# A change to a kernel

A Trainium2 kernel in raw Bass. Each change is traced through the code before it is run; then its result is given, and at the end why.

## The inputs

From the reference program:

~~~python
D_MODEL = 1024
BATCH = 1
SEQ = 512
DEPTH = 1
HEAD_DIM = 128
HEADS_PER_GROUP = 4
DILATION_GROUPS = ((128, 1), (512, 4), (2048, 16))
N_GROUPS = 3
ATT_WIDTH = HEADS_PER_GROUP * HEAD_DIM
QKV_WIDTH = N_GROUPS * ATT_WIDTH
BAND_BLOCK = 128
LRU_WIDTH = D_MODEL
LRU_BLOCKS = 16
LRU_BLOCK_DIM = LRU_WIDTH // LRU_BLOCKS
CONV_WIDTH = 4
LRU_C = 8.0
N_BRANCHES = 2
NORM_EPS = 1e-6
NEG_INF = -1e30
SPLIT_SIZES = (QKV_WIDTH, QKV_WIDTH, QKV_WIDTH, ATT_WIDTH, LRU_WIDTH, LRU_WIDTH, N_BRANCHES * D_MODEL)
IN_WIDTH = 3 * QKV_WIDTH + ATT_WIDTH + 2 * LRU_WIDTH + N_BRANCHES * D_MODEL
DEPTH_2 = 2
GRID_W = 64
CTX_LEN = 256
D_MIX = D_MODEL
N_MIXERS = 4
GROUP_W = D_MIX // N_MIXERS
N_PARTS = 10
D_IN = N_PARTS * GROUP_W
CONV_A_K = 31
DIFF_HEADS = 4
DIFF_DQK = GROUP_W // (2 * DIFF_HEADS)
DIFF_DV = 2 * DIFF_DQK
ROPE_HALF = DIFF_DQK // 2
ROPE_BASE = 10000.0
Q_BLOCK = 128
CHUNK = 128
SG_GROUPS = 4
SG_DIM = GROUP_W // SG_GROUPS
CONV_D_K = 3
D_FF = 4 * D_MODEL
def setup_inputs(seed=0):
    out = dict(first_inputs(seed))
    for name, value in second_inputs(seed + 1).items():
        if name != "x":
            out[name + "_2"] = value
    return out
def setup_inputs(seed=0):
    import zlib
    import numpy as np
    out = dict(_drawn_inputs(seed))
    spreads = {}
    factors = {'b_mod': 3.873,
     'g_pre': 3.011,
     'conv_b': 6.335,
     'b_rg': 60.387,
     'b_ig': 48.782,
     'g_post': 3.747,
     'conv_a_b_2': 8.0,
     'ln_a_g_2': 7.551,
     'ln_a_b_2': 64.0,
     'lam_q1_2': 4.619,
     'lam_k1_2': 6.512,
     'lam_q2_2': 8.0,
     'lam_k2_2': 8.0,
     'subln_g_2': 7.421,
     'sg_ln_g_2': 8.0,
     'sg_ln_b_2': 64.0,
     'sg_b_2': 7.877,
     'norm2_g_2': 4.059}
    for name, (base, spread) in spreads.items():
        noise = np.random.default_rng([zlib.crc32(name.encode()), seed]).standard_normal(out[name].shape)
        drawn = base * np.exp(spread * noise) if base else spread * noise
        out[name] = __import__('jax').numpy.asarray(drawn.astype(out[name].dtype))
    for name, factor in factors.items():
        out[name] = (out[name] * factor).astype(out[name].dtype)
    return out
~~~

## The kernel

This version passes the check below. Parts that the changes do not touch are left out, as marked.

~~~python
import math
from contextlib import ExitStack
import numpy as np
import concourse.bass as bass
from concourse import mybir
F32 = mybir.dt.float32
F32R = mybir.dt.float32r
ACT = mybir.ActivationFunctionType
ALU = mybir.AluOpType
AX_X = mybir.AxisListType.X
P = 128
D = 1024
KT = D // P
T = 512
# ... lines 15 to 19 left out
CW = 256
WF = KT * CW
L2 = 2
GW = 256
TAPS_A = 31
FF = 4096
NFB = FF // D
XPA = TX + 60
XPD = TX + 4
CONV_STEPS = 2 * TAPS_A
# ... lines 30 to 36 stand in the diff
C_MRG = C_GL + N_GL
C_PB = C_MRG + N_MRG
C_ATT = C_PB + N_PB
C_PA = C_ATT + 2 * N_ATT
C_WO = C_PA + N_PA
C_L = C_WO + N_WO
N_WIN, N_WOUT, N_FF = 10, 4, 8 * NFB
HANDED = (C_GL + 1, C_MRG + N_MRG + 1, C_ATT + 1)
N_L = N_WIN + N_WOUT + N_FF
N_CHUNKS = C_L + L2 * N_L
M1, M2 = 3 * KT, 6 * KT
# ... lines 48 to 67 stand in the diff
            take(C_L + N_WIN + N_WOUT + 8 * b + m_, 2 if m_ < 4 else 1)
    assert t == N_MV
    return slots
MV_SLOTS = mv_slots()
# ... lines 72 to 77 left out
VOFF, NV = {}, 0
for _n, _k in VECS:
    VOFF[_n] = (NV, _k)
    NV += _k
class Plan:
    def __init__(self, l):
        self.per = 5 if l == 0 else 4
        self.units = 4 * self.per
        self.cut = 3 * self.per
        self.u0 = 20 * l
        self.a, self.b = (6, 68) if l == 0 else (6, 65)
        self.v_t = 1
        self.mean, self.sums, self.spread, self.turn, self.mix = (53, 56, 57, 60, 62) if l == 0 else (44, 49, 52, 56, 59)
# ... lines 91 to 101 left out
class Map:
    def __init__(self, nc, base):
        self.nc, self.base = nc, ceil32(base)
    def at(self, name, shape, kb, dt=F32):
        n = 4
        for s in shape[1:]:
            n *= s
        assert self.base + int(kb * 1024) + n <= self.nc.sbuf_usable_end, name
        return self.nc.alloc_sbuf_tensor_at(name, list(shape), dt, offset=self.base + int(kb * 1024))
class Chain:
    def __init__(self, eng, sem):
        self.eng, self.sem, self.n = eng, sem, 0
    def link(self, ins):
        ins.then_inc(self.sem, 1)
# ... lines 116 to 130 stand in the diff
            sem(f"{name}_{x}") for x in ("scaled", "high", "shifted", "low"))
def tile(ap, i):
    return ap[:, bass.ds(i, 1), :].rearrange("p o t -> p (o t)")
def build(nc, wst, mst, cbt, vec, xin, cin, gst, cst, msk, rop, row, sgw, sgb, out):
    with ExitStack() as ctx:
# ... lines 136 to 147 stand in the diff
        mvc = m.at("mvc", [P, 2 * M2], 86.0625)
        consts = m.at("consts", [P, 4 * P], 86.5)
        ident, ones, perm = consts[:, 0:P], consts[:, P:2 * P], consts[:, 2 * P:3 * P]
        avg = consts[:, 3 * P:4 * P]
        small = m.at("small", [P, 512], 88.5)
        mask = m.at("mask", [P, 772], 90.5)
        hxh = m.at("hxh", [P, KT, T], 96, F32R)
        hxl = m.at("hxl", [P, KT, T], 112, F32R)
        def vcol(name, j=0, n=None):
            o, k = VOFF[name]
            return vecs[:, o + j:o + (k if n is None else j + n)]
        cols = [0]
        def scol(n):
# ... lines 161 to 168 stand in the diff
        sdx, rsx, sdq, rsq, epsc = scol(4), scol(4), scol(2), scol(2), scol(1)
        nmx, lsum, rsum = scol(2), scol(2), scol(2)
        mod2_0 = cols[0]
# ... lines 172 to 178 left out
        banks = ctx.enter_context(nc.psum_tensor("banks", [P, 8, 512], F32))
        acc = banks[:, 0:4, :].rearrange("p (c b) t -> p c (b t)", c=2)
        aux = banks[:, 4:8, :]
# ... lines 182 to 185 left out
        score = flat[:, 2560:4096]
        y_att = [flat[:, 2048 + 1024 * c:2048 + 1024 * c + TX] for c in range(2)]
# ... lines 188 to 193 stand in the diff
        gates = m.at("gates", [P, 2 * KT, T], 128)
        gate_a = gates[:, 0:KT, :]
        mv_sb = m.at("mv_sb", [P, D], 156)
        mix = gates[:, KT:2 * KT, :]
        uc = m.at("uc", [P, KT, T], 160)
# ... lines 199 to 202 left out
        r_, i_, tau, a_, z_, x_ = (lr[:, k, :] for k in range(6))
        wgate = m.at("wgate", [P, 2, 2 * P], 76)
        qkvg = m.at("qkvg", [P, 2 * N_ATT, T], 160)
        att = m.at("att", [P, 4, T], 76)
        vn = m.at("vn", [P, 12, P], 200)
        s_sb = m.at("s_sb", [P, 2, 768], 48)
        pt = m.at("pt", [P, 2, 768], 54)
        ath = m.at("ath", [P, 4, T], 160, F32R)
        atl = m.at("atl", [P, 4, T], 168, F32R)
        o32 = m.at("o32", [P, KT, T], 176)
        nsq = m.at("nsq", [P, KT, T], 160)
        nt_ = m.at("nt_", [P, 2, T], 192)
# ... lines 215 to 250 left out
        fxl = m.at("fxl", [P, KT, T], 160, F32R)
        fch = m.at("fch", [P, KT, TC], 176, F32R)
# ... lines 253 to 259 stand in the diff
        mv_loaded = [sem(f"mv_loaded{s}") for s in range(MV_RING)]
        mv_used, mv_half = sem("mv_used"), sem("mv_half")
        ld_c1, ld_c2 = sem("ld_c1"), sem("ld_c2")
        acc_ready = [sem(f"acc_ready{c}") for c in range(2)]
        acc_free = [sem(f"acc_free{c}") for c in range(2)]
        silu_c = sem("silu_c")
        mod_cols = sem("mod_cols")
        dve_step = sem("dve_step")
        qk_dram = [nc.dram_tensor(f"qk_parts{l}", (4, 2, P, TX), F32, kind="Internal").ap() for l in range(L2)]
        x_dram = [nc.dram_tensor(f"x_kept{l}", (P, KT, T), F32, kind="Internal").ap() for l in range(L2)]
        qk_kept = [sem(f"qk_kept{b}") for b in range(2)]
        x_kept = sem("x_kept")
        stacked = [sem(f"stacked{b}") for b in range(2)]
        x_back = [sem(f"x_back{b}") for b in range(2)]
        SX = Side(sem, "x_norm", T, aux[:, 3, 0:4], aux[:, 1, 0:T], sdx, rsx, ntx)
        SC = Side(sem, "c_norm", TC, aux[:, 0, 0:2], aux[:, 2, 0:TC], sdq, rsq, ntc)
        eps_set, coefs = sem("eps_set"), sem("coefs")
        ctx_part, x_part, ctx_free, x_free = (sem(x) for x in ("ctx_part", "x_part", "ctx_free", "x_free"))
        u_tap0 = sem("u_tap0")
        g_loaded = [sem(f"g_loaded{s}") for s in range(2)]
# ... lines 280 to 282 left out
        at_vt, at_vn, at_s, at_m, at_nm, at_e, at_p, at_t, at_pt, at_o, at_out = (
            sem(f"at_{x}") for x in ("vt", "vn", "s", "m", "nm", "e", "p", "t", "pt", "o", "out"))
# ... lines 285 to 288 left out
        ld_ctx, ld_vec = sem("ld_ctx"), sem("ld_vec")
# ... lines 290 to 295 left out
        m_mean, m_cen, m_sq, m_st, m_sd, m_rs, m_bc, m_t, m_fin, gelus = (
            sem(f"ln_{x}") for x in ("mean", "cen", "sq", "st", "sd", "rs", "bc", "t", "fin", "gelu"))
# ... lines 298 to 300 left out
        q_s, q_m, q_e, q_w, q_t, q_pt, q_o, q_on = (
            sem(f"diff_{x}") for x in ("s", "m", "e", "w", "t", "pt", "o", "on"))
        o_sq, o_var, o_sd, o_n, o_t = (sem(f"sub_{x}") for x in ("sq", "var", "sd", "n", "t"))
        sg_added = sem("sg_added")
# ... lines 305 to 311 stand in the diff
            n_ff.append(Norm(SX, True))
            c_mix.append(Norm(SC, True))
# ... lines 314 to 317 left out
        def attend(pe, hp):
            base = 8 * hp
            for c in range(2):
                pe.wait_ge(acc_free[c], C_ATT + (hp + 1) * N_ATT)
# ... lines 322 to 369 left out
        def attend_act(act, hp):
            base = 8 * hp
            def exps(u):
                act.wait_ge(at_nm, u + 1)
                act.activation(s_sb[:, u % 2, :], s_sb[:, u % 2, :], ACT.Exp, bias=nmx[:, u % 2:u % 2 + 1],
                               accum_out=lsum[:, u % 2:u % 2 + 1]).then_inc(at_e, 1)
# ... lines 376 to 422 left out
        def layer(pe, l, gemm, norm_sums, norm_spread, wait_low, weights, step):
# ... lines 424 to 426 left out
            nj = 6 if l == 0 else 4
# ... lines 428 to 444 left out
            def scores(v):
                h, j = v // p.per, v % p.per
                st = stack[h % 2]
# ... lines 448 to 671 left out
        def layer_act(act, l, split, norm_square, norm_root, norm_high, mod_shift):
# ... lines 673 to 760 left out
            def scaled(v):
# ... lines 762 to 764 left out
                for e in range(1 if j < 4 else 2):
                    ins = act.activation(onat[:, j + e, 64 * h:64 * h + 64], vals[:, 64 * e:64 * e + 64], ACT.Identity,
                                         scale=drs[:, z + 2 * e:z + 2 * e + 1])
# ... lines 768 to 923 left out
            if l == 0:
# ... lines 925 to 931 stand in the diff
                for k in range(KT):
                    norm_high(SX, n_mix[1], hxh, k, mod_shift(0, k, 0))
# ... lines 934 to 939 left out
        def layer_dve(dve, link, l, split, norm_inverse, norm_scale, modulate, modulation, coefficients):
# ... lines 941 to 943 left out
            nj = wx // P
# ... lines 945 to 958 left out
            def rotate(b):
                src, scale = qk[b], (QSCALE, 1.0)[b]
# ... lines 961 to 975 left out
            def conv(count):
                for _ in range(min(count, CONV_STEPS - taps[0])):
                    tap, c = taps[0] // 2, taps[0] % 2
# ... lines 979 to 982 left out
                    else:
                        dve.wait_ge(conv_step, CONV_STEPS * l + taps[0] - 1)
                        ins = dve.scalar_tensor_tensor(aconv[:, c, 0:wc], gpad[:, c, tap:tap + wc], w,
# ... lines 986 to 988 left out
            for j in range(5):
                n = base + j
                if j == 1:
                    dve.wait_ge(pads, l + 1)
                    for c in range(2):
                        dve.wait_ge(acc_free[c], n + 1)
                        for o, d, w in ((0, 15, T), (T, T + 45, TC))[:2 if two else 1]:
                            ins = dve.tensor_tensor(gpad[:, c, d:d + w], av[:, c, o:o + w], sigt[:, c, o:o + w], ALU.mult)
# ... lines 997 to 1160 left out
            def residual(t, c, part, segs, done):
                for z in segs:
# ... lines 1163 to 1165 left out
                    ins = dve.scalar_tensor_tensor(x_, acc[:, c, o:o + w], small[:, bass.ds(2 * t + g0, 1)], x_,
# ... lines 1167 to 1199 left out
            def ff(b, end=False):
                for i in range(2):
                    for s in range(2):
                        n = 8 * b + (base + 2 * i + s)
                        for c in range(2):
# ... lines 1205 to 1211 left out
                            ins = dve.tensor_tensor(fxl[:, t, :], fsq[:, c, 0:T], fxh[:, t, :].bitcast(F32), ALU.subtract)
                            if two:
                                ins = dve.tensor_tensor(fcl[:, t, :], fsq[:, c, T:TX], fch[:, t, :].bitcast(F32),
# ... lines 1215 to 1218 left out
                for i in range(4):
# ... lines 1220 to 1240 left out
                    if end and two and i == 2:
                        ff_modulation(b, 7)
                        dve.wait_ge(mv_used, N_MV)
            for b in range(NFB):
                ff(b, end=(b == NFB - 1))
        @block.sync
        def _(sync):
# ... lines 1248 to 1263 stand in the diff
                else:
                    sync.wait_ge(x_done, KT)
                sync.dma_start(x_dram[l], xT[:]).then_inc(x_kept, 16)
# ... lines 1267 to 1289 left out
            def bring_back(l, part):
# ... lines 1291 to 1293 left out
                sync.dma_start(xT[:, k, :], x_dram[l][:, k, :]).then_inc(x_back[part], 16)
                if part and l == 0:
                    sync.dma_start(cT[:], cin).then_inc(x_back[1], 16)
            for n in range(N_CHUNKS):
                if n == C_L + N_WIN + N_WOUT:
                    sync.wait_ge(y_lo, KT)
                    sync.dma_start(rows[:], row[1]).then_inc(ld_rows[1], 16)
                    sync.dma_start(rope[:], rop).then_inc(ld_rope[1], 16)
                l, j = divmod(n - C_L, N_L)
                if l >= 0 and j == 0:
# ... lines 1304 to 1310 stand in the diff
                if l >= 0 and j == 3:
                    keep_qk(l, 1)
# ... lines 1313 to 1317 left out
            for k in range(KT):
                sync.wait_ge(x_done, KT + k + 1)
                sync.dma_start(out[:, k, :], xT[:, k, :]).then_inc(stored, 16)
            sync.wait_ge(stored, 16 * KT)
        @block.gpsimd
        def _(pool):
# ... lines 1324 to 1330 stand in the diff
                    pool.wait_ge(SC.shifted, KT * q.m + k + 1)
                    pool.tensor_tensor(hcl[:, k, :], ntc[:, k % 3, :], hch[:, k, :].bitcast(F32), ALU.subtract
                                       ).then_inc(SC.low, 1)
# ... lines 1334 to 1340 stand in the diff
            pool.wait_ge(atl_done, 4)
            pool.dma_start(cT[:], cin).then_inc(ld_ctx, 16)
            add_square(SX, n_post, nsq, 1)
# ... lines 1344 to 1367 left out
        def _(pe):
            def gemm(n, s, rhs, first=False, ready=None, between={}, order=tuple(range(KT)), at=None):
                weights(n)
                steps = [(k, c) for k in order for c in range(2)] if ready else \
                    [(k, c) for c in range(2) for k in order]
                for k, c in steps:
# ... lines 1374 to 1387 stand in the diff
                pe.wait_ge(d.squared, KT * (q.i + 1))
                for j in range(d.nj):
                    last = pe.matmul(d.st[:, j:j + 1], sq[:, slot, j * P:(j + 1) * P], ones[:, 0:1], start=False,
                                     stop=True, skip_group_check=True)
                last.then_inc(d.summed, 1)
# ... lines 1393 to 1396 left out
                                     start=True, stop=True)
                last.then_inc(d.spread, 1)
# ... lines 1399 to 1409 stand in the diff
                        last = pe.matmul(o, w[:, k, c, :], r[part][:, k, :],
                                         start=(k == order[0] and w is wh and part == 0),
# ... lines 1412 to 1422 stand in the diff
                    pe.wait_ge(lru_ri, 2 * j)
                for g in range(2):
                    last = pe.matmul(aux[:, 1 + g, :], wgate[:, j % 2, g * P:(g + 1) * P], tile(uc, j),
# ... lines 1426 to 1428 left out
            for j in range(N_PB):
                gemm(C_PB + j, j % 2, [(bh, bl, 0, T)], at=own_bank,
                     ready=None if j else lambda k: pe.wait_ge(lru_lo, k + 1))
            for hp in range(2):
# ... lines 1433 to 1445 stand in the diff
                    if c < 2:
                        pe.wait_ge(acc_free[c], n)
# ... lines 1448 to 1454 left out
                    last.then_inc(pa_ready if c < 2 else acc_ready[c % 2], 1)
# ... lines 1456 to 1477 left out
            for l in range(L2):
                layer(pe, l, gemm, norm_sums, norm_spread, wait_low, weights, step)
            norm_sums(SX, n_fin, nsqf)
            norm_spread(SX, n_fin)
# ... lines 1482 to 1500 stand in the diff
                act.wait_ge(d.summed, q.i + 1)
                act.activation(d.sd, d.st, ACT.Sqrt, bias=epsc, scale=1.0 / D).then_inc(d.rooted, 1)
            def norm_high(d, q, hi, k, shift):
                act.wait_ge(d.scaled, KT * q.m + k + 1)
                act.activation(hi[:, k, :], d.nt[:, k % 3, :], ACT.Identity, bias=shift).then_inc(d.high, 1)
                if d is SC:
                    act.wait_ge(d.high, KT * q.m + k + 1)
                    act.activation(d.nt[:, k % 3, :], d.nt[:, k % 3, :], ACT.Identity, bias=shift).then_inc(d.shifted, 1)
# ... lines 1509 to 1542 stand in the diff
                    for c in range(2):
                        act.wait_ge(acc_ready[c], 2 * i + s + C_GL + 1)
                        act.activation(tile(sg, 4 * i + 2 * s + c), own_bank(s, c), ACT.Silu
# ... lines 1546 to 1548 left out
            def merged(j):
                for c in range(2):
                    act.wait_ge(acc_ready[c], C_MRG + j + 1)
                    if j == N_MRG - 1:
                        act.wait_ge(mv_used, MV_SLOTS[C_MRG - 1][-1] + 1)
# ... lines 1554 to 1628 left out
            for l in range(L2):
                layer_act(act, l, split, norm_square, norm_root, norm_high, mod_shift)
        @block.vector
        def _(dve):
# ... lines 1633 to 1648 stand in the diff
                        if t > M1:
                            dve.wait_ge(mv_half, t - M1)
                        dve.scalar_tensor_tensor(out, w, 1.0, c2[:, 0], ALU.mult, ALU.mult,
                                                 accum_out=mvc[:, col:col + 1]).then_inc(mv_half, 1)
                        dve.scalar_tensor_tensor(w, w, 1.0, c2[:, 1], ALU.mult, ALU.mult,
                                                 accum_out=mvc[:, col + 1:col + 2]).then_inc(mv_used, 1)
            def norm_inverse(d, q):
                dve.wait_ge(d.rooted, q.i + 1)
                dve.reciprocal(d.rs, d.sd).then_inc(d.inverted, 1)
            def norm_scale(d, q, src, k, scale):
                if k == 0:
                    dve.wait_ge(d.spread, q.i + 1)
                if k >= 3:
                    dve.wait_ge(d.low, KT * q.m + k - 2)
                dve.scalar_tensor_tensor(d.nt[:, k % 3, :], src[:, k, :], scale, d.bc, ALU.mult, ALU.mult
                                         ).then_inc(d.scaled, 1)
            def norm_low(d, q, hi, lo, k, shift):
                dve.wait_ge(d.high, KT * q.m + k + 1)
                dve.scalar_tensor_tensor(lo[:, k, :], d.nt[:, k % 3, :], shift, hi[:, k, :].bitcast(F32),
                                         ALU.add, ALU.subtract).then_inc(d.low, 1)
# ... lines 1669 to 1679 left out
            def coefficients(l):
                link(dve.tensor_tensor(mod2, mvc[:], vcol(f"ada_b{l}"), ALU.add))
                for i, g in enumerate(("n1g", "n2g")):
                    o = 2 * KT * (3 * i + 1)
# ... lines 1684 to 1696 stand in the diff
            link(dve.tensor_tensor(l_z, l_z, l_e, ALU.mult))
            link(dve.tensor_tensor(l_z2, l_z, l_z, ALU.mult))
            link(dve.tensor_scalar(l_q, l_z2, 1.0 / 19, None, ALU.mult))
            for d in range(17, 1, -2):
                link(dve.scalar_tensor_tensor(l_q, l_q, 1.0 / d, l_z2, ALU.add, ALU.mult))
            link(dve.scalar_tensor_tensor(l_q, l_q, 1.0, l_z, ALU.add, ALU.mult))
# ... lines 1703 to 1744 stand in the diff
                dve.wait_ge(lru_ta, 2 * j + 2)
                link(dve.tensor_tensor(z_, a_, a_, ALU.mult))
                dve.scalar_tensor_tensor(z_, z_, 1.0, tau, ALU.add, ALU.mult).then_inc(lru_z, 1)
# ... lines 1748 to 1753 left out
                dve.tensor_tensor(tile(bl, j), x_, tile(bh, j).bitcast(F32), ALU.subtract).then_inc(lru_lo, 1)
            split(C_MRG + N_MRG + 1)
            for i in range(0, N_PB // 2):
                for s in range(2):
                    for c in range(2):
                        dve.wait_ge(acc_ready[c], 2 * i + s + C_PB + 1)
                        g = tile(gates, 4 * i + (KT + 2 * s + c))
                        dve.tensor_tensor(g, own_bank(s, c), g, ALU.mult).then_inc(acc_free[c], 1)
                    split(2 * i + s + C_PB + 2)
                    modulation(MV_SLOTS[2 * i + s + C_PB])
            for hp in range(2):
                n0 = C_ATT + hp * N_ATT
                for i in range(0, N_ATT // 2 - 1):
                    for s in range(2):
                        n = 2 * i + s + n0
# ... lines 1769 to 1784 stand in the diff
                dve.tensor_tensor(atl[:, k, :], att[:, k, :], ath[:, k, :].bitcast(F32), ALU.subtract
                                  ).then_inc(atl_done, 1)
            for j in range(N_PA):
                for c in range(4):
                    t = 4 * j + c
                    dve.wait_ge(pa_ready if c < 2 else acc_ready[c % 2], 2 * j + c + 1 if c < 2 else C_PA + j + 1)
                    ins = dve.tensor_tensor(nt_[:, t % 2, :], acc[:, c % 2, 0:T], gate_a[:, t, :], ALU.mult)
                    ins.then_inc(pa_free if c < 2 else acc_free[c % 2], 1)
                    dve.wait_ge(pa_free if c < 2 else acc_free[c % 2], 2 * j + c + 1 if c < 2 else C_PA + j + 1)
                    dve.tensor_tensor(mix[:, t, :], mix[:, t, :], nt_[:, t % 2, :], ALU.add).then_inc(mix_done, 1)
# ... lines 1795 to 1798 left out
            for j in range(N_WO):
                n = C_WO + j
                for c in range(2):
                    dve.wait_ge(SX.squared, KT * n_post.i + 2 * j + c + 1)
# ... lines 1803 to 1806 left out
                if j == 1:
                    norm_inverse(SC, c_mix[0])
                if j == 2:
                    modulate(SC, c_mix[0], cT, hch, hcl, 0, 1, turns=range(4, KT + 1))
            norm_inverse(SX, n_post)
            dve.wait_ge(SX.spread, n_post.i + 1)
            for k in range(KT + 1):
                if k < KT:
                    if k > 1:
                        dve.wait_ge(x_done, k - 1)
                    dve.scalar_tensor_tensor(nt_[:, k % 2, :], o32[:, k, :], r1[:, k:k + 1], SX.bc, ALU.mult, ALU.mult
# ... lines 1818 to 1839 left out
def layout(inp):
# ... lines 1841 to 1844 left out
    for hp in range(2):
# ... lines 1846 to 1862 left out
    cbt = [np.broadcast_to(r, (P, D)) for r in (inp["c"][0], inp["c_2"][0], inp["c_ctx_2"])]
# ... lines 1864 to 1879 left out
    gst = np.zeros((KT, P, 2, P), np.float32)
# ... lines 1881 to 1897 left out
def tables():
    ident = np.eye(P, dtype=np.float32)
    ones = np.ones((P, P), np.float32)
# ... lines 1901 to 1904 left out
    cst = np.concatenate([ident, ones, perm, np.full((P, P), 1.0 / GW, np.float32)], 1)
# ... lines 1906 to 1911 left out
    msk = np.concatenate([band, np.zeros((P, 1)), g1, g2], 1).astype(np.float32)
# ... lines 1913 to 1933 left out
~~~

## The check

Each version is built for the chip and then run in the instruction-level simulator with its race detector on. The run must end, and the outputs must be finite and agree with the reference within bounds. A version can fail by a data race, a semaphore race, a deadlock, NaN or inf, wrong values, a read of memory that it has not written, or a refusal by the build. The simulator fills memory that was never written with NaN and refuses most reads of bytes that still belong to an earlier tile.

## Change 1, to the kernel above

~~~diff
--- before.py
+++ after.py
@@ -30,7 +30,6 @@
 QSCALE = 32 ** -0.5
 W_IN_ORDER = (0, 1, 2, 3, 4, 6, 5, 8, 9, 7)
 Y_ORDER = (4, 5, 6, 7, 0, 1, 2, 3)
-N_SMALL = 3 * 16
 N_U, N_GL, N_MRG, N_PB, N_ATT, N_PA, N_WO = 4, 4, 8, 4, 10, 2, 4
 C_U = 0
 C_GL = C_U + N_U
@@ -48,20 +47,25 @@
 N_MV = M1 + L2 * M2
 MV_RING = 3
 W_RING = 3
+N_FIRST = 3
+def w_place(n):
+    return n if n < 5 else n % W_RING
+def mv_tile(t):
+    return t // 2 + (0 if t % 2 else KT) if t < 2 * KT else t
 def mv_slots():
     slots, t = {}, 2 * KT
     def take(n, count):
         nonlocal t
         slots[n] = range(t, t + count)
         t += count
-    for n in range(C_U, C_U + N_U):
-        take(n, 2)
     for n in range(C_GL, C_GL + N_GL):
         take(n, 3)
     for n in range(C_PB, C_PB + N_PB):
         take(n, 3)
     for n in range(C_ATT, C_ATT + N_ATT - 2):
         take(n, 3)
+    for n in range(C_ATT + N_ATT, C_ATT + 2 * N_ATT - 2):
+        take(n, 1)
     assert t == M1 + M2
     for b in range(NFB):
         for m_ in range(8):
@@ -116,15 +120,16 @@
         self.n += 1
         self.eng.wait_ge(self.sem, self.n)
 class Norm:
-    def __init__(self, side, modulates):
-        self.i, self.m = side.norms, side.modulating
+    def __init__(self, side, modulates, added=True):
+        self.i, self.m, self.a = side.norms, side.modulating, (KT - 2) * side.adding
         side.norms += 1
         side.modulating += modulates
+        side.adding += added
 class Side:
     def __init__(self, sem, name, w, st, bc, sd, rs, nt):
         self.w, self.nj = w, w // P
         self.st, self.bc, self.sd, self.rs, self.nt = st, bc, sd, rs, nt
-        self.norms = self.modulating = 0
+        self.norms = self.modulating = self.adding = 0
         self.squared, self.added, self.summed, self.rooted, self.inverted, self.spread = (
             sem(f"{name}_{x}") for x in ("squared", "added", "summed", "rooted", "inverted", "spread"))
         self.scaled, self.high, self.shifted, self.low = (
@@ -136,12 +141,15 @@
         m = Map(nc, nc.sbuf_base)
         def sem(name):
             return ctx.enter_context(nc.semaphore(name))
-        raw = [m.at(f"raw{s}", [P, WF], 8 * s) for s in range(W_RING)]
-        wlo = [m.at(f"wlo{s}", [P, WF], 8 * s, F32R) for s in range(W_RING)]
-        whi = [m.at(f"whi{s}", [P, WF], 24 + 8 * s, F32R) for s in range(2)]
+        raw_f = m.at("raw_f", [P, N_FIRST, WF], 0)
+        wlo_f = m.at("wlo_f", [P, N_FIRST, WF], 0, F32R)
+        whi_f = m.at("whi_f", [P, N_FIRST, WF], 24, F32R)
+        raw = [raw_f[:, s, :] for s in range(N_FIRST)] + [m.at(f"raw{s}", [P, WF], kb) for s, kb in ((3, 136), (4, 184))]
+        wlo = [wlo_f[:, s, :] for s in range(N_FIRST)] + [m.at(f"wlo{s}", [P, WF], kb, F32R) for s, kb in ((3, 136), (4, 184))]
+        whi = [whi_f[:, s, :] for s in range(N_FIRST)] + [m.at("whi3", [P, WF], 144, F32R)]
         c2b = m.at("c2b", [P, 2, D], 40)
         mvr = m.at("mvr", [P, MV_RING, D], 48)
-        c1b = m.at("c1b", [P, D], 176)
+        c1b = m.at("c1b", [P, D], 200)
         xT = m.at("xT", [P, KT, T], 60)
         cT = m.at("cT", [P, KT, TC], 76)
         vecs = m.at("vecs", [P, NV], 84)
@@ -161,8 +169,7 @@
             cols[0] += n
             return small[:, cols[0] - n:cols[0]]
         mod1 = scol(24)
-        a1, r1 = scol(8), scol(8)
-        sp0 = cols[0]
+        a1, a1_0, r1 = scol(8), scol(8), scol(8)
         sp, nsp = scol(8), scol(8)
         l_abs, l_e, l_z, l_z2, l_q, l_m = (scol(8) for _ in range(6))
         varc, sdc, rsc = scol(8), scol(8), scol(8)
@@ -188,6 +195,8 @@
         mv_ps = aux[:, 1:3, :].rearrange("p a b -> p (a b)")
         ps_st = aux[:, 3, 0:16]
         def own_bank(n, c):
+            if n in (2, 3):
+                return aux[:, 2 * c + n - 2, :]
             return acc[:, c, T * (n % 2):T * (n % 2) + T]
         auxf = aux.rearrange("p a b -> p (a b)")
         bcast = aux[:, 1:3, :].rearrange("p a b -> p (a b)")
@@ -253,7 +262,11 @@
         fcl = m.at("fcl", [P, KT, TC], 184, F32R)
         relu = m.at("relu", [P, 2, TX], 192)
         fsq = m.at("fsq", [P, 2, TX], 198)
-        ld_small = sem("ld_small")
+        ld_const, ld_mask = sem("ld_const"), sem("ld_mask")
+        ld_x = [sem(f"ld_x{i}") for i in range(2)]
+        w_first = [sem(f"w_first{k}") for k in range(4)]
+        first_hi, first_lo = sem("first_hi"), sem("first_lo")
+        w_next = [sem(f"w_next{s}") for s in range(2)]
         w_loaded = [sem(f"w_loaded{s}") for s in range(W_RING)]
         w_hi = sem("w_hi")
         w_lo = sem("w_lo")
@@ -305,7 +318,7 @@
         f_relu, f_hi, f_sq, f_lo = (sem(f"ff_{x}") for x in ("relu", "hi", "sq", "lo"))
         qk_hi, qk_lo = sem("qk_hi"), sem("qk_lo")
         stored = sem("stored")
-        n_pre, n_post = Norm(SX, True), Norm(SX, False)
+        n_pre, n_post = Norm(SX, True, added=False), Norm(SX, False)
         n_mix, n_ff, c_mix, c_ff = [], [], [], []
         for l in range(L2):
             n_mix.append(Norm(SX, True))
@@ -925,7 +938,7 @@
                 for c in range(2):
                     act.wait_ge(x_free, c + 1)
                     if c:
-                        act.wait_ge(SX.added, (KT - 2) * n_mix[1].i + 1)
+                        act.wait_ge(SX.added, n_mix[1].a + 1)
                     act.activation(nsq3[:, 1 if c else KT - 2, :], xT[:, KT - 2 + c, :], ACT.Square).then_inc(SX.squared, 1)
                 norm_root(SX, n_mix[1])
                 act.wait_ge(coefs, 3)
@@ -1248,16 +1261,26 @@
             def load_mv(t):
                 if t >= MV_RING:
                     sync.wait_ge(mv_used, t - MV_RING + 1)
-                sync.dma_start(mvr[:, t % MV_RING, :], mst[t]).then_inc(mv_loaded[t % MV_RING], 16)
+                sync.dma_start(mvr[:, t % MV_RING, :], mst[mv_tile(t)]).then_inc(mv_loaded[t % MV_RING], 16)
             def load_w(n):
-                if n >= W_RING:
-                    sync.wait_ge(acc_ready[1], n - W_RING + 1)
+                sync.wait_ge(acc_ready[1], n - W_RING + 1)
                 sync.dma_start(raw[n % W_RING][:], wst[n]).then_inc(w_loaded[n % W_RING], 16)
             for t in range(2 * KT):
                 load_mv(t)
-                if t in (7, 11):
-                    load_w(t // 4 - 1)
-            load_w(2)
+                if t % 2:
+                    if t > 8:
+                        sync.wait_ge(first_hi, t // 2 - 3)
+                    f = slice(CW * (t // 2), CW * (t // 2) + CW)
+                    sync.dma_start(raw_f[:, :, f], wst[0:N_FIRST, :, f].rearrange("n p f -> p n f")).then_inc(w_first[t // 2 % 4], 16)
+            for n in (N_FIRST, N_FIRST + 1):
+                sync.dma_start(raw[n][:], wst[n]).then_inc(w_next[n - N_FIRST], 16)
+            sync.wait_ge(acc_ready[1], N_FIRST)
+            sync.dma_start(raw[5 % W_RING][:], wst[5]).then_inc(w_loaded[5 % W_RING], 16)
+            for v in range(2):
+                sync.dma_start(c2b[:, v, :], cbt[1 + v]).then_inc(ld_c2, 16)
+            for j in range(2):
+                sync.dma_start(wgate[:, j, :], gst[j]).then_inc(g_loaded[j], 16)
+            sync.dma_start(mask[:], msk).then_inc(ld_mask, 16)
             def keep_x(l):
                 if l:
                     sync.wait_ge(x_free, 2)
@@ -1304,7 +1327,7 @@
                     keep_x(l)
                 for t in MV_SLOTS.get(n, ()):
                     load_mv(t)
-                if n + W_RING < N_CHUNKS:
+                if 5 < n + W_RING < N_CHUNKS:
                     load_w(n + W_RING)
                 if l >= 0 and j == 2:
                     keep_qk(l, 0)
@@ -1324,7 +1347,7 @@
             def add_square(d, q, sq, k):
                 pool.wait_ge(d.squared, KT * q.i + k + 1)
                 if k > 1:
-                    pool.wait_ge(d.added, (KT - 2) * q.i + k - 1)
+                    pool.wait_ge(d.added, q.a + k - 1)
                 pool.tensor_tensor(sq[:, 0, :], sq[:, 0, :], sq[:, k, :], ALU.add).then_inc(d.added, 1)
             def context_low(q, turns=range(KT)):
                 for k in turns:
@@ -1334,7 +1357,6 @@
             def add_squares(d, q, sq):
                 for k in range(1, KT - 1):
                     add_square(d, q, sq, k)
-            add_squares(SX, n_pre, nsq)
             pool.wait_ge(at_out, 16)
             pool.dma_start(rope[:], rop).then_inc(ld_rope[0], 16)
             pool.dma_start(rows[:], row[0]).then_inc(ld_rows[0], 16)
@@ -1374,14 +1396,14 @@
                     if (c, k) in between:
                         between[c, k]()
                     if k == order[0] and not first:
-                        pe.wait_ge(acc_free[c], n if at is None or n in HANDED else n - 1)
+                        pe.wait_ge(acc_free[c], n if at is None or n in HANDED else n - 3 if n < 6 else n - 1)
                     if ready and c == 0:
                         ready(k)
                     last = step(n, s, k, c, rhs, order, at and (lambda r: at(n, c)))
                     if k == order[-1]:
                         last.then_inc(acc_ready[c], 1)
             def norm_sums(d, q, sq, slot=KT - 1):
-                pe.wait_ge(d.added, (KT - 2) * (q.i + 1))
+                pe.wait_ge(d.added, q.a + KT - 2)
                 for j in range(d.nj):
                     pe.matmul(d.st[:, j:j + 1], sq[:, 0, j * P:(j + 1) * P], ones[:, 0:1], start=(j == 0), stop=False,
                               skip_group_check=True)
@@ -1399,11 +1421,11 @@
             def wait_low(d, q, k):
                 pe.wait_ge(d.low, KT * q.m + k + 1)
             def weights(n):
-                pe.wait_ge(w_hi, n + 1)
-                pe.wait_ge(w_lo, n + 1)
+                pe.wait_ge(w_hi, n + 1 - N_FIRST)
+                pe.wait_ge(w_lo, n + 1 - N_FIRST)
             def step(n, s, k, c, rhs, order=(0, KT - 1), at=None):
                 wh = whi[s][:].rearrange("p (k c f) -> p k c f", k=KT, f=P)
-                wl = wlo[n % W_RING][:].rearrange("p (k c f) -> p k c f", k=KT, f=P)
+                wl = wlo[w_place(n)][:].rearrange("p (k c f) -> p k c f", k=KT, f=P)
                 for w, part in ((wh, 0), (wh, 1), (wl, 0)):
                     for r in rhs:
                         o = at(r) if at else acc[:, c, r[2]:r[2] + r[3]]
@@ -1412,11 +1434,25 @@
                                          stop=(k == order[-1] and w is wl))
                 return last
             HX = [(hxh, hxl, 0, T)]
-            pe.wait_ge(ld_small, N_SMALL)
-            norm_sums(SX, n_pre, nsq)
+            pe.wait_ge(ld_const, 16)
+            for k in range(KT):
+                pe.wait_ge(SX.squared, k + 1)
+                for j in range(SX.nj):
+                    last = pe.matmul(SX.st[:, j:j + 1], nsq[:, k, j * P:(j + 1) * P], ones[:, 0:1],
+                                     start=(k == 0 and j == 0), stop=(k == KT - 1), skip_group_check=True)
+            last.then_inc(SX.summed, 1)
             norm_spread(SX, n_pre)
-            for n in range(C_MRG):
-                gemm(n, n % 2, HX, first=(n < 2), ready=None if n else lambda k: wait_low(SX, n_pre, k), at=own_bank)
+            for k in range(KT):
+                pe.wait_ge(first_lo, k + 1)
+                wait_low(SX, n_pre, k)
+                for n in range(N_FIRST):
+                    for c in range(2):
+                        last = step(n, n, k, c, HX, at=lambda r: own_bank(n, c))
+                        if k == KT - 1:
+                            last.then_inc(acc_ready[c], 1)
+            gemm(N_FIRST, N_FIRST, HX, first=True, at=own_bank)
+            for n in range(N_FIRST + 1, C_MRG):
+                gemm(n, n % 2, HX, at=own_bank)
             for j in range(N_MRG):
                 pe.wait_ge(g_loaded[j % 2], 16 * (j // 2) + 16)
                 if j:
@@ -1433,13 +1469,12 @@
                 for i in range(0, N_ATT // 2):
                     for s in range(2):
                         gemm(C_ATT + hp * N_ATT + 2 * i + s, s, HX, at=own_bank)
-                pe.wait_ge(mv_used, M1 + M2)
+                pe.wait_ge(mv_used, MV_SLOTS[C_ATT + (hp + 1) * N_ATT - 3][-1] + 1)
                 attend(pe, hp)
             pe.wait_ge(atl_done, 4)
             for j in range(N_PA):
                 n = C_PA + j
-                pe.wait_ge(w_hi, n + 1)
-                pe.wait_ge(w_lo, n + 1)
+                weights(n)
                 wh = whi[n % 2][:].rearrange("p (k c f) -> p k c f", k=4, f=P)
                 wl = wlo[n % W_RING][:].rearrange("p (k c f) -> p k c f", k=4, f=P)
                 for c in range(4):
@@ -1482,19 +1517,18 @@
         @block.scalar
         def _(act):
             act.dma_start(c1b[:], cbt[0]).then_inc(ld_c1, 16)
+            act.dma_start(consts[:], cst).then_inc(ld_const, 16)
+            for i in range(2):
+                act.dma_start(xT[:, 4 * i:4 * i + 4, :], xin[:, 4 * i:4 * i + 4, :]).then_inc(ld_x[i], 16)
             act.dma_start(vecs[:], vec).then_inc(ld_vec, 16)
-            act.dma_start(xT[:], xin).then_inc(ld_small, 16)
-            act.dma_start(consts[:], cst).then_inc(ld_small, 16)
-            act.dma_start(mask[:], msk).then_inc(ld_small, 16)
-            for j in range(2):
-                act.dma_start(wgate[:, j, :], gst[j]).then_inc(g_loaded[j], 16)
-            for v in range(2):
-                act.dma_start(c2b[:, v, :], cbt[1 + v]).then_inc(ld_c2, 16)
             def split(n):
-                act.wait_ge(w_loaded[n % W_RING], 16 * (n // W_RING) + 16)
-                if n > 1:
-                    act.wait_ge(acc_ready[1], n - 1)
-                act.activation(whi[n % 2][:], raw[n % W_RING][:], ACT.Copy).then_inc(w_hi, 1)
+                if n < 5:
+                    act.wait_ge(w_next[n - N_FIRST], 16)
+                else:
+                    act.wait_ge(w_loaded[n % W_RING], 16 * ((n - 5) // W_RING) + 16)
+                if n > N_FIRST:
+                    act.wait_ge(acc_ready[1], n - 1 if n > 5 else n - 3)
+                act.activation(whi[n % 2 if n > N_FIRST else n][:], raw[w_place(n)][:], ACT.Copy).then_inc(w_hi, 1)
             def norm_square(d, src, sq, k):
                 act.activation(sq[:, k, :], src[:, k, :], ACT.Square).then_inc(d.squared, 1)
             def norm_root(d, q):
@@ -1509,34 +1543,47 @@
             def mod_shift(part, k, z):
                 o = mod2_0 + 2 * (3 * KT * part + k) + z
                 return small[:, o:o + 1]
+            def first_high(k):
+                f = slice(CW * k, CW * k + CW)
+                act.wait_ge(w_first[k % 4], 16 * (k // 4) + 16)
+                act.activation(whi_f[:, :, f], raw_f[:, :, f], ACT.Copy).then_inc(first_hi, 1)
+            def mod_column(k):
+                act.wait_ge(mv_used, 2 * k + 1)
+                act.activation(a1[:, k:k + 1], mvc[:, KT + k:KT + k + 1], ACT.Identity, bias=a1_0[:, k:k + 1],
+                               scale=vcol("g_pre", k, 1)).then_inc(mod_cols, 1)
+                act.wait_ge(mv_used, 2 * k + 2)
+                act.activation(mod1[:, k:k + 1], mvc[:, k:k + 1], ACT.Identity, bias=vcol("b_mod", k, 1)
+                               ).then_inc(mod_cols, 1)
             act.wait_ge(ld_c1, 16)
             act.activation(c1b[:], c1b[:], ACT.Silu).then_inc(silu_c, 1)
-            act.wait_ge(ld_small, N_SMALL)
+            for k in range(KT):
+                act.wait_ge(ld_x[k // 4], 16)
+                norm_square(SX, xT, nsq, k)
+            act.wait_ge(eps_set, 1)
+            norm_root(SX, n_pre)
+            first_high(0)
             act.wait_ge(ld_vec, 16)
+            act.wait_ge(eps_set, 2)
+            mod_column(0)
             for k in range(KT):
-                norm_square(SX, xT, nsq, k)
-            for s in range(2):
-                split(s)
+                act.wait_ge(mod_cols, 2 * k + 2)
+                norm_high(SX, n_pre, hxh, k, mod1[:, k:k + 1])
+                if k + 1 < KT:
+                    first_high(k + 1)
+                    mod_column(k + 1)
+            split(N_FIRST)
+            for n in range(N_U):
+                for c in range(2):
+                    t = 2 * n + c
+                    act.wait_ge(acc_ready[c], n + 1)
+                    act.activation(tile(uc, t), own_bank(n, c), ACT.Identity, bias=vcol("conv_b", t, 1),
+                                   scale=vcol("conv_w", 4 * t, 1)).then_inc(u_tap0, 1)
+                if n in (0, 2):
+                    split(4 + n // 2)
             act.activation(l_abs, vcol("lru"), ACT.Abs).then_inc(lru_e, 1)
             act.wait_ge(lru_e, 1)
             act.activation(l_e, l_abs, ACT.Exp, scale=-1.0).then_inc(lru_e, 1)
-            act.wait_ge(eps_set, 1)
-            norm_root(SX, n_pre)
-            act.wait_ge(mod_cols, 1)
-            for k in range(KT):
-                norm_high(SX, n_pre, hxh, k, mod1[:, k:k + 1])
-            for i in range(0, N_U // 2):
-                for s in range(2):
-                    for c in range(2):
-                        t = 2 * s + c
-                        act.wait_ge(acc_ready[c], 2 * i + s + 1)
-                        act.activation(tile(uc, 4 * i + t), own_bank(s, c), ACT.Identity,
-                                       bias=vecs[:, bass.ds(4 * i + (VOFF["conv_b"][0] + t), 1)],
-                                       scale=vecs[:, bass.ds(16 * i + (VOFF["conv_w"][0] + 4 * t), 1)]
-                                       ).then_inc(u_tap0, 1)
-                    split(2 * i + s + 2)
             act.wait_ge(ld_c2, 32)
-            act.wait_ge(mv_used, M1)
             act.activation(c2b[:], c2b[:], ACT.Silu).then_inc(silu_c, 1)
             for i in range(0, N_GL // 2):
                 for s in range(2):
@@ -1633,16 +1680,18 @@
             chain = Chain(dve, dve_step)
             link = chain.link
             def split(n):
-                r = n % W_RING
-                dve.wait_ge(w_hi, n + 1)
-                dve.tensor_tensor(wlo[r][:], raw[r][:], whi[n % 2][:].bitcast(F32), ALU.subtract).then_inc(w_lo, 1)
+                r = w_place(n)
+                dve.wait_ge(w_hi, n + 1 - N_FIRST)
+                dve.tensor_tensor(wlo[r][:], raw[r][:], whi[n % 2 if n > N_FIRST else n][:].bitcast(F32), ALU.subtract
+                                  ).then_inc(w_lo, 1)
             def modulation(tiles, out=mv_ps):
                 for t in tiles:
                     r = t % MV_RING
                     dve.wait_ge(mv_loaded[r], 16 * (t // MV_RING) + 16)
                     if t < M1:
+                        col = mv_tile(t)
                         dve.scalar_tensor_tensor(mvr[:, r, :], mvr[:, r, :], 1.0, c1b[:], ALU.mult, ALU.mult,
-                                                 accum_out=mvc[:, t:t + 1]).then_inc(mv_used, 1)
+                                                 accum_out=mvc[:, col:col + 1]).then_inc(mv_used, 1)
                     else:
                         col = 2 * ((t - M1) % M2)
                         w, c2 = mvr[:, r, :], c2b[:]
@@ -1684,13 +1733,50 @@
                     dve.scalar_tensor_tensor(coef[i], mod2[:, o:o + 2 * KT], 1.0, vcol(f"{g}{l}"), ALU.add, ALU.mult
                                              ).then_inc(coefs, 1)
                     dve.wait_ge(coefs, 2 * l + i + 1)
+            def first_low(k):
+                f = slice(CW * k, CW * k + CW)
+                dve.wait_ge(first_hi, k + 1)
+                dve.tensor_tensor(wlo_f[:, :, f], raw_f[:, :, f], whi_f[:, :, f].bitcast(F32), ALU.subtract
+                                  ).then_inc(first_lo, 1)
             dve.memset(epsc, EPS).then_inc(eps_set, 1)
             for c in range(2):
                 dve.memset(lam_p[:, c:c + 1], 0.0).then_inc(f_sq, 1)
             dve.wait_ge(silu_c, 1)
-            modulation(range(2 * KT))
-            for s in range(2):
-                split(s)
+            modulation(range(4))
+            dve.wait_ge(ld_vec, 16)
+            dve.scalar_tensor_tensor(a1_0, vcol("b_mod", KT, KT), 1.0, vcol("g_pre"), ALU.add, ALU.mult).then_inc(eps_set, 1)
+            norm_inverse(SX, n_pre)
+            first_low(0)
+            for k in range(KT):
+                dve.wait_ge(mod_cols, 2 * k + 1)
+                norm_scale(SX, n_pre, xT, k, a1[:, k:k + 1])
+                if k == 0:
+                    first_low(1)
+                elif k + 1 < KT:
+                    modulation((2 * k + 2,))
+                norm_low(SX, n_pre, hxh, hxl, k, mod1[:, k:k + 1])
+                if 0 < k < KT - 1:
+                    modulation((2 * k + 3,))
+                    first_low(k + 1)
+            split(N_FIRST)
+            def convolved(n):
+                for c in range(2):
+                    t = 2 * n + c
+                    dve.wait_ge(u_tap0, t + 1)
+                    for tap in range(1, 4):
+                        o = tile(uc, t)[:, tap:T]
+                        ins = dve.scalar_tensor_tensor(o, own_bank(n, c)[:, 0:T - tap], vcol("conv_w", 4 * t + tap, 1), o,
+                                                       ALU.mult, ALU.add)
+                        if tap < 3:
+                            link(ins)
+                        else:
+                            ins.then_inc(acc_free[c], 1)
+            convolved(0)
+            split(4)
+            convolved(1)
+            convolved(2)
+            split(5)
+            convolved(3)
             dve.wait_ge(lru_e, 2)
             link(dve.tensor_scalar(l_z2, l_e, 2.0, None, ALU.add))
             link(dve.reciprocal(l_z, l_z2))
@@ -1703,42 +1789,14 @@
             link(dve.tensor_scalar(l_m, vcol("lru"), -8.0, 0.0, ALU.mult, ALU.max))
             link(dve.scalar_tensor_tensor(sp, l_q, 16.0, l_m, ALU.mult, ALU.add))
             dve.tensor_scalar(nsp, sp, -1.0, None, ALU.mult).then_inc(lru_sp, 1)
-            dve.wait_ge(ld_vec, 16)
-            dve.wait_ge(mv_used, 2 * KT)
-            link(dve.tensor_tensor(mod1[:, 0:2 * KT], mvc[:, 0:2 * KT], vcol("b_mod", 0, 2 * KT), ALU.add))
-            dve.scalar_tensor_tensor(a1, mod1[:, KT:2 * KT], 1.0, vcol("g_pre"), ALU.add, ALU.mult
-                                     ).then_inc(mod_cols, 1)
-            norm_inverse(SX, n_pre)
-            dve.wait_ge(mod_cols, 1)
-            for k in range(KT + 1):
-                if k < KT:
-                    norm_scale(SX, n_pre, xT, k, a1[:, k:k + 1])
-                if k > 0:
-                    norm_low(SX, n_pre, hxh, hxl, k - 1, mod1[:, k - 1:k])
-            for i in range(N_U // 2):
-                for s in range(2):
-                    for c in range(2):
-                        t = 2 * s + c
-                        dve.wait_ge(u_tap0, 4 * i + t + 1)
-                        for tap in range(1, 4):
-                            o = tile(uc, 4 * i + t)[:, tap:T]
-                            ins = dve.scalar_tensor_tensor(
-                                o, own_bank(s, c)[:, 0:T - tap], vecs[:, bass.ds(16 * i + (VOFF["conv_w"][0] + 4 * t + tap), 1)],
-                                o, ALU.mult, ALU.add)
-                            if tap < 3:
-                                link(ins)
-                            else:
-                                ins.then_inc(acc_free[c], 1)
-                    split(2 * i + s + 2)
-                    modulation(MV_SLOTS[2 * i + s])
-            dve.wait_ge(mv_used, M1)
-            link(dve.tensor_tensor(mod1[:, 2 * KT:3 * KT], mvc[:, 2 * KT:3 * KT], vcol("b_mod", 2 * KT, KT), ALU.add))
-            dve.tensor_tensor(r1, mod1[:, 2 * KT:3 * KT], vcol("g_post"), ALU.mult).then_inc(mod_cols, 1)
             dve.wait_ge(silu_c, 2)
             for i in range(0, N_GL // 2):
                 for s in range(2):
                     split(2 * i + s + C_GL + 2)
                     modulation(MV_SLOTS[2 * i + s + C_GL], mv_sb[:])
+            dve.wait_ge(mv_used, M1)
+            link(dve.tensor_tensor(mod1[:, 2 * KT:3 * KT], mvc[:, 2 * KT:3 * KT], vcol("b_mod", 2 * KT, KT), ALU.add))
+            dve.tensor_tensor(r1, mod1[:, 2 * KT:3 * KT], vcol("g_post"), ALU.mult).then_inc(mod_cols, 1)
             for j in range(N_MRG):
                 if j:
                     split(C_MRG + j + 1)
@@ -1769,16 +1827,17 @@
                         dve.wait_ge(acc_ready[1], n + 1)
                         dve.tensor_copy(tile(qkvg, 4 * i + 2 * s + 1), own_bank(n, 1)).then_inc(acc_free[1], 1)
                         split(n + 2)
-                        if hp == 0:
-                            modulation(MV_SLOTS[n])
+                        modulation(MV_SLOTS[n])
                 n = n0 + N_ATT - 2
                 dve.wait_ge(acc_ready[1], n + 1)
                 dve.tensor_copy(qkvg[:, 2 * (N_ATT - 2) + 1, :], own_bank(n, 1)).then_inc(acc_free[1], 1)
                 split(n + 2)
                 split(n + 3)
-                if hp == 0:
+                if hp:
                     dve.wait_ge(mv_used, M1 + M2)
                     coefficients(0)
+                else:
+                    dve.wait_ge(ld_mask, 16)
                 attend_dve(dve, link, hp)
             for k in range(4):
                 dve.wait_ge(ath_done, k + 1)
~~~

### Trace

1. Hunks, in order.
- Constants: `N_SMALL` goes; `w_place`, `mv_tile` come; `mv_slots` drops the U chunks and adds one tile for each of eight chunks of the second attention pass.
- `Norm.a` and `Side.adding` replace `(KT-2)*i` for `added`.
- Buffers: `raw_f`/`wlo_f` at 0, `whi_f` at 24 KB, extra raw slots at 136 and 184, `whi3` at 144, `c1b` at 200; `sp0` goes, `a1_0` comes.
- `own_bank` sends n = 2, 3 to aux. New semaphores replace `ld_small`.
- sync: sliced first weights, later c2b, wgate and mask, a new `load_w` gate.
- pool: `add_squares` for `n_pre` goes.
- PE: first three chunks interleaved over k, new acc_free thresholds, a new `mv_used` wait before `attend`.
- ACT and DVE: new prologue, `split` indices, `convolved`, r1 later, modulation in both `hp` passes.

2. Tile counts. GL takes 4×3 from 16 to 28, PB reaches 40, ATT 8×3 reaches 64, the second pass 8×1 reaches 72. M1+M2 = 24+48 = 72, so the assert holds. `mv_tile(2k)` is KT+k and `mv_tile(2k+1)` is k; `mod_column(k)` waits `mv_used` 2k+1 before reading `mvc[KT+k]` and 2k+2 before `mvc[k]`. The pairing is right.

3. Does the prologue lock up? sync loads t=3 after mv_used 1, then slice 1; t=9 needs mv_used 7, then `first_hi` 1. DVE does t=0..3, then at k=1 tiles 4 and 5, at k=3 tiles 8 and 9, at k=6 tiles 14 and 15. ACT at k=3 does `first_high(4)`, needing slice 4, sent after t=9 and thus after mv_used 7, which k=2's `modulation((6,))` supplies. At the end slice 7 needs first_hi 4, long reached. No cycle.

4. Are the prologue operands ordered? DVE reads `a1[:,k]` after mod_cols 2k+1. `norm_low` reads `mod1[:,k]` after high k+1, which ACT issues after its own wait for mod_cols 2k+2. xT reaches DVE through ACT's `ld_x` waits, summed, rooted, inverted and spread. Closed.

5. PSUM of the first chunks. n=0 has banks 0 and 2, n=1 banks 1 and 3, n=2 aux 0 and aux 2; `SX.bc` is aux 1 and `st` aux 3. n=3 takes aux 1 and 3 without an acc_free wait, but PE has already passed `wait_low(SX, n_pre, 7)`, after every bc read. The statistics matmul sets start only at k=0, j=0; the Trainium skill's PSUM page says that clears the bank's bits, so columns 1 to 3 overwrite first and then add.

6. acc_free. n=4 waits 1, given by `convolved(0)` on the same banks. n=5 stands in `HANDED`, so it waits 5: four frees by DVE plus chunk 4's, which lie in partly omitted ACT lines. Whatever their order, five means all five. n=6 also waits 5, which covers chunk 4.

7. Weight slots. `split(4)` writes whi[0] after acc_ready[1] ≥ 1; `split(5)` writes whi[1] after 2; `split(6)` waits 5 for chunk 4. raw[2] is refilled with chunk 5 after acc_ready[1] ≥ 3. w_loaded counts: n=5, 6, 7 each expect 16, n=8 expects 32; the loads agree. c2b at 40..48 KB overlies whi_f slot 2 (24+16 = 40) and is loaded after the same wait for 3. `weights(3)` needs w_hi ≥ 1, which `split(3)` gives.

8. r1 moved after GL. By then t=24..27 have written mvc columns 0..7; r1 reads columns 16..23, untouched. ACT's reads of 0..7 precede high 8, for which DVE waited. The users of 176..204 KB in this phase stand partly in omitted lines; nothing is claimed there.

9. Norm counters: `n_post.a` is 0 and norm_sums waits 6, matching pool's six adds. Mask: DVE waits `ld_mask` before `attend_dve` at hp = 0.

10. Modulation in the second attention pass. C_ATT = 4+4+8+4 = 20, so chunks 20..29 are pass 0 and 30..39 pass 1. Tile 64 belongs to chunk 30. The PE wait before `attend(pe, 0)` is now only `MV_SLOTS[27][-1] + 1` = 64. Is the ring storage free during attention? `mvr` is `[P, MV_RING, D]` at 48: 3×1024×4 = 12 KB, 48..60. `s_sb` is `[P, 2, 768]` at 48, 48..54, and `pt` the same size at 54, 54..60. They are the same bytes.

11. When is tile 64 issued? At n=29 sync runs `load_w(32)`, which waits `acc_ready[1]` ≥ 32-3+1 = 30. That is met when gemm 29, the last of pass 0, ends, before PE enters `attend(pe, 0)`. At n=30 `load_mv(64)` waits mv_used ≥ 62 only; DVE reaches that at chunk 27. Then `sync.dma_start(mvr[:, 1, :], ...)` writes 52..56 KB.

12. What touches 52..56 KB then? `s_sb[:, 1, :]` is 51..54 and `pt[:, 0, :]` 54..57. ACT's `exps(u)` for odd u reads and writes `s_sb[:, u % 2, :]` after `at_nm`, in pass 0. No printed wait makes sync hold tile 64 until attention ends: the next gate, `load_w(33)` with acc_ready[1] ≥ 31, comes after `load_mv(64)` in the same trip. Could omitted sync lines hold it? None lies between n=29's load_w and n=30's load_mv except the few after `keep_qk`, which the change did not alter.

13. Could attention be ordered after the load by some consumer instead? DVE waits `mv_loaded[1]` for tile 64 only in pass 1's `modulation(MV_SLOTS[30])`, after `attend_dve` of pass 0. PE waits 64, thus tiles 0..63 only. So DMA and attention are unordered in both directions, and tile 64's contents can be overwritten before DVE reads them.

14. Tile 65 follows acc_ready[1] ≥ 31, so after PE's attention of pass 0. Pass 1's `attend` waits 72, so tiles 64..71 are consumed first. The aux banks 1 and 2 written in pass 1 come after `split(n + 2)`, whose w_hi ACT gives after its own pass 0. Only tile 64 is exposed.

15. Forecast: the prologue holds; the fault expected first is the unordered DMA of modulation tile 64 into 52..56 KB against `s_sb` and `pt` during the first attention pass. The missing order exists on every schedule, so the race detector should report it before any wrong output is compared.

Verdict before the run: it fails with a data race (chance of passing: 8 in 100).

### Result

The version failed with a data race.

~~~text
RaceCondition: Single-core race (core 0)
WRITE(s_sb_80) without proper synchronization with prior op WRITE(mvr_58) that updates mv_loaded1 to 352, but this WRITE only waited on mv_loaded1 >= 336. The prior op is SDMA packets on HWDGE queue of SP (qSPDynamicHW) engines 0,1,2,3,4,5,6,7,8,9,10,11,12,13,14,15 (#107 on engine 0).
Prior Instruction I-337 :  SP DMACopy wait:S[mv_used]>=62 out=[dt.float32@mvr_58_set+1024:[[3072, 128], [1, 1024]]] in=[dt.float32@in_mst_set+8388608:[[1024, 128], [1, 1024]]] queue=qSPDynamicHW mode=Copy oob_is_err=True cce_op=AluOpType.bypass single_packet=False ant_dge_precooked=True  update:S[mv_loaded1]+=16
Current Instruction I-14800 : DVE TensorScalarPtr wait:S[at_s]>=2 out=[dt.float32@s_sb_80_set+768:[[1536, 128], [1, 512]]] in=[dt.float32@banks_set+1024:[[4096, 128], [1, 512]], 0.08838834764831845, dt.float32@mask_66_set+2:[[772, 128], [1, 512]]] op0=AluOpType.mult reverse0=False op1=AluOpType.add reverse1=False apply_transpose=False is_tensor_scalar_addr=False is_scalar_tensor_tensor=True is_tensor_tensor_scan=False negate_second_output=False 
~~~

## Trying a fix

Steps 10 to 13 found this fault. `in_mst_set+8388608` is tile 64 and `mv_loaded1` 352 its count; 336 is tile 61's. I-14800, waiting `at_s>=2`, writes `s_sb[:, 1, :]`. The load must wait for gemm 30, `acc_ready[1]` at 31; tiles 65 to 71 already follow it.

~~~diff
--- before.py
+++ after.py
@@ -1326,4 +1326,6 @@
                 if l >= 0 and j == 0:
                     keep_x(l)
+                if n == C_ATT + N_ATT:
+                    sync.wait_ge(acc_ready[1], n + 1)
                 for t in MV_SLOTS.get(n, ()):
                     load_mv(t)
~~~

PE issues gemm 30 after `attend(pe, 0)`, so its count of 31 should put tile 64 behind the uses of `s_sb` and `pt`. `load_w(33)` makes sync wait for 31 in the same trip, and chunks 30 to 32 have their weights by then, so no deadlock is added. Pass 1 attention waits for `mv_used` 72. The remaining risk is a later fault in left-out users of the moved buffers or the `small` columns. Chance of passing: 82 in 100.

The patched version passed the check.

The run confirms that holding tile 64 until gemm 30 has ended removes the reported race, and shows no second fault; the patched version was not run on a chip. That PE ends its part in `attend(pe, 0)` only after the DVE and ACT uses of `s_sb` and `pt` rests on left-out lines of the attention code; the clean race check supports it. This cures the fault. It gives up an early load of tile 64 alongside the first attention pass, and also waits for gemm 30 itself, a count that `load_w(33)` asks of sync next anyway. Issuing that load ahead of tile 64 would supply the same order.

## Why change 1 failed

A load into shared bytes has to be ordered against every use of those bytes through the buffers laid over them, both when it lands and until it is read. In the version before the change, PE waited for all `M1 + M2` = 72 tiles before either attention pass, which protected these bytes.

A chip could compute wrong values: the code lets attention overwrite a landed tile 64 before the second pass reads it, or a late DMA overwrite scores. The Trainium skill's page "Trainium Architecture — The Big Picture" calls unsynced concurrent access to the same memory a real hazard. No chip run is shown (not run).

The trace in hindsight. The forecast was right. Steps 10 to 13 decided it and hold: the tile, its gate, its ring slot and the lowered PE wait all recount. Step 12 quoted ACT's `exps`; the message names an earlier toucher, DVE's write of scores. Step 12 on sync lines and step 14 on ACT's order rest partly on left-out lines. Step 14's finding that only tile 64 is exposed agrees with the patched version, which holds back that tile alone and passed. The pass also supports the prologue, PSUM and weight-slot checks in the simulator.

To carry over. When loads into a ring are moved to a later phase and a full-count wait is lowered, list every buffer placed over the ring's bytes. Check that each use there is ordered with the newly late loads, both their landing and their reading.
